# A change to a kernel

A Trainium2 kernel in raw Bass. Each change is traced through the code before it is run; then its result is given, and at the end why.

## The inputs

From the reference program:

~~~python
D_MODEL = 2048
BATCH = 1
SEQ = 256
DEPTH = 1
HEAD_DIM = 128
ROPE_FRAC_DIV = 4
ROPE_DIM = HEAD_DIM // ROPE_FRAC_DIV
ROPE_THETA = 500000.0
DSA_HEADS = 8
DSA_W = DSA_HEADS * HEAD_DIM
DSA_Q_RANK = 512
IDX_HEADS = 16
IDX_DIM = 64
IDX_ROPE_DIM = IDX_DIM // ROPE_FRAC_DIV
IDX_TOPK = 256
IDX_Q_BLOCK = 128
MOBA_HEADS = 8
MOBA_W = MOBA_HEADS * HEAD_DIM
MOBA_BLOCK = 256
MOBA_TOPK = 3
MOBA_Q_BLOCK = 32
MEM_LEN = 256
MEM_HEADS = 4
MEM_HEAD_DIM = 128
MEM_W = MEM_HEADS * MEM_HEAD_DIM
D_FF = 4 * D_MODEL
EPS = 1e-6
IN_SIZES = (DSA_Q_RANK, DSA_W, DSA_W, IDX_DIM, IDX_HEADS, MOBA_W, MOBA_W, MOBA_W, D_MODEL, D_MODEL)
IN_COLS = DSA_Q_RANK + 2 * DSA_W + IDX_DIM + IDX_HEADS + 3 * MOBA_W + 2 * D_MODEL
N_HEADS = D_MODEL // HEAD_DIM
N_FOX_HEADS = N_HEADS // 2
N_NSA_HEADS = N_HEADS - N_FOX_HEADS
NSA_GROUP = 4
NSA_KV_HEADS = N_NSA_HEADS // NSA_GROUP
D_MIX = (N_FOX_HEADS + N_NSA_HEADS) * HEAD_DIM
CMP_BLOCK = 32
CMP_STRIDE = 16
SLC_BLOCK = 64
SLC_TOPK = 16
def setup_inputs(seed=0):
    out = dict(first_inputs(seed))
    for name, value in second_inputs(seed + 1).items():
        if name != "x":
            out[name + "_2"] = value
    return out
def setup_inputs(seed=0):
    import zlib
    import numpy as np
    out = dict(_drawn_inputs(seed))
    spreads = {}
    factors = {'g_mix': 3.197,
     'g_cq': 4.022,
     'g_mem_q': 8.0,
     'g_mem_kv': 8.0,
     'g_ff': 2.864,
     'attn_norm_2': 4.362,
     'fox_q_norm_2': 8.0,
     'fox_k_norm_2': 8.0,
     'nsa_q_norm_2': 8.0,
     'cmp_k_norm_2': 8.0,
     'slc_k_norm_2': 8.0,
     'win_k_norm_2': 8.0,
     'cmp_pos_k_2': 30.991,
     'cmp_pos_v_2': 21.368,
     'ffn_norm_2': 4.322}
    for name, (base, spread) in spreads.items():
        noise = np.random.default_rng([zlib.crc32(name.encode()), seed]).standard_normal(out[name].shape)
        drawn = base * np.exp(spread * noise) if base else spread * noise
        out[name] = __import__('jax').numpy.asarray(drawn.astype(out[name].dtype))
    for name, factor in factors.items():
        out[name] = (out[name] * factor).astype(out[name].dtype)
    return out
~~~

## The kernel

This version passes the check below. Parts that the changes do not touch are left out, as marked.

~~~python
from contextlib import ExitStack
import numpy as np
import concourse.bass as bass
from concourse import mybir
F32 = mybir.dt.float32
F32R = mybir.dt.float32r
I32 = mybir.dt.int32
ALU = mybir.AluOpType
ACT = mybir.ActivationFunctionType
AX = mybir.AxisListType
P = 128
SEQ = 256
NT = SEQ // P
D = 2048
KT = D // P
CH = 512
HD = 128
EPS = 1e-6
NEG = -1e30
FAR = 1e33
TAKEN = -3.0e38
SCALE = HD ** -0.5
TOPK = min(256, SEQ // 4)
IDX_H, IDX_D = 16, 64
W_IDX_SCALE = IDX_H ** -0.5 * IDX_D ** -0.5
ROPE_HALF = 16
THETA = 500000.0
FF = 8192
FF2 = 5632
RING = 4
GROUP = 2 * CH
CMP_N, CMP_STRIDE, CMP_LEN = 15, 16, 32
CMP_W = 2 * (CMP_N + 1)
NSA_HEADS, KV_HEADS = 8, 2
SLOPES = [2.0 ** (-8.0 * (h + 1) / NSA_HEADS) for h in range(NSA_HEADS)]
MAGIC = 12582912.0
TWO_PI = (6.28125, float(np.float32(2 * np.pi - 6.28125) - np.float32(2 * np.pi - 6.28125) % np.float32(2.0 ** -20)))
TWO_PI = TWO_PI + (2 * np.pi - TWO_PI[0] - TWO_PI[1],)
PI_IN = 3.1415925
CQ, KA, VA, KIDX, QB, KB, VB, GLA, GLB = 0, 512, 1536, 2560, 2640, 3664, 4688, 5712, 7760
QF, KF, VF, FG, QN, KC, KS, KW, GT = 0, 1024, 2048, 3072, 3080, 4104, 4616, 5128, 5640
NSA_SHARES = (6, 13, 12, 9, 9, 9)
VA_PART, VF_PART = 368, 352
G_ROWS = {"g_mix": 0, "g_mem_q": 16, "g_mem_kv": 32, "g_ff": 48, "attn_norm_2": 64, "ffn_norm_2": 80,
          "g_cq": 96, "fox_q_norm_2": 100, "fox_k_norm_2": 101, "nsa_q_norm_2": 102, "cmp_k_norm_2": 103,
          "slc_k_norm_2": 104, "win_k_norm_2": 105, "g_final": 106}
N_GROWS = 122
NORMED = {"hnorm", "kv"}
def gemm(w, row0, col0, kt, src, k0=0, width=CH, need=(), rows=False, step=(0, 0), cols2=None, kind="gemm", gk=2, **more):
    return dict(w=w, row0=row0, col0=col0, kt=kt, src=src, k0=k0, n=width, need=need, rows=rows, step=step,
                cols2=cols2, kind=kind, gk=gk, count=8 if kind == "cmp" else kt // gk, **more)
def groups_of(c):
    return [("G", dict(chunk=c, i=i)) for i in range(c["count"])]
def weave(c, side=(), start=1):
    main, side = groups_of(c), list(side)
    slots = len(main) - start + 1
    out, done = [], 0
    for i, item in enumerate(main):
        out.append(item)
        if i + 1 >= start:
            want = -(-len(side) * (i + 2 - start) // slots)
            out += side[done:want]
            done = want
    out += side[done:] + [("H" if c.get("ev") in NORMED else "E", c)]
    return [x for item in out for x in (item if isinstance(item, list) else [item])]
def lead(c, steps, ahead=2):
    out = list(steps[:ahead])
    for i, item in enumerate(groups_of(c)):
        out += [item] + list(steps[ahead + i:ahead + i + 1])
    return out + [("E", c)]
def squares(m, c=None, of="x"):
    return ("Q", dict(of=of, m=m, rows=c or dict(r_fixed=0)))
def turn(src, col, to, k, rows, **more):
    return ("T", dict(src=src, col=col, to=to, k=k, rows=rows, **more))
def turns(c, to, k, **more):
    return [turn("stage", 2 * i * P, to, k + 2 * i, c, **more) for i in range(2)]
def filled(steps):
    return [(what["k"], what) for _, what in steps]
def attention(units):
    out, m, values = [], len(units), []
    for i in range(m + 2):
        one, two = [], []
        if 1 <= i <= m:
            one.append(("N", units[i - 1]))
            two.append(("P", dict(unit=units[i - 1], slot=(i - 1) % 3)))
        if i < m:
            one.append(("S", units[i]))
        if i >= 2:
            values.append(("O", dict(units=[units[i - 2]], slots=[(i - 2) % 3], k=units[i - 2]["k"])))
            two.append(values[-1])
        out += [x for x in (one, two) if x]
    return out, values
def nsa_attention(units):
    out, m, values = [], len(units), []
    for i in range(m + 1):
        one, two = [], []
# ... lines 97 to 107 left out
    return out, values
def cut(steps, n, weights=None):
    weights = weights or [1] * n
    ends = [sum(weights[:i]) * len(steps) // sum(weights) for i in range(n + 1)]
    return [steps[a:b] for a, b in zip(ends, ends[1:])]
def plan():
    rows_x = dict(r_fixed=0)
    xt = [turn("x", 2 * i * P, "A", 2 * i, rows_x, gain="g_mix") for i in range(8)]
    seq = [("init", {}), ("V", dict(which=0))]
    def w_in(col, ev, **more):
        return gemm("w_in", 0, col, KT, "A", ev=ev, rstd="h", **more)
    cq = gemm("w_in", 0, CQ, KT, "A", need=filled(xt), ev="cq", rstd="h", rows=True)
# ... lines 120 to 149 left out
    steps, o_dsa = attention(dsa)
    part = cut(steps, 2)
# ... lines 152 to 155 left out
    steps, o_moba = attention(moba)
    part = cut(steps, 4)
    part[0] = turns(qb[1], "qb", 4, scale=SCALE) + part[0]
# ... lines 159 to 163 left out
    pend, merged = [], []
# ... lines 165 to 168 left out
        pend = [turn("sa", i * CH + 2 * k * P, "A", 4 * i + 2 * k, yb) for k in range(2)]
# ... lines 170 to 181 left out
    steps, o_mem = attention([dict(kind="mem", q="qm", kk="km", v="vm", h=h, kh=h, k=h) for h in range(4)])
# ... lines 183 to 189 left out
    pend = hf[4:6] + [squares(3, mo[3])] + hf[6:]
    def up(i, half, **more):
        return gemm("w_ff1", 0, (2 * i + half) * CH, KT, "A", ev="relu2", rstd="h", step=(0, 2 * CH), rows=True, **more)
# ... lines 193 to 210 left out
    seq = [("load_gain", {})]
    distances = [("distances", dict(part=i)) for i in range(8)]
    down = [gemm("w_ff2", (turns_ff - 1) * 2 * CH, m * CH, 8, "B", 0, need=filled(ta2 + tb) if m < 2 else (),
                 ev="addx", off=m * CH, rows=True) for m in range(4)]
    xt = [turn("x", 2 * i * P, "A", 2 * i, down[i // 2], gain="attn_norm_2", nth=i + 1) for i in range(8)]
    twice = [("twice", dict(m=m, rows=down[m])) for m in range(4)]
    (a0, a1, a2, a3), (b0, b1, b2, b3) = groups_of(down[0]), groups_of(down[1])
    seq += [a0, b0, tb[0], a1, tb[1], b1, distances[0], a2, distances[1], a3, ("E", down[0]), b2, distances[2], b3, ("E", down[1])]
    seq += weave(down[2], [squares(0, down[0])] + xt[:2] + [distances[3], twice[0]], 1)
    seq += weave(down[3], [squares(1, down[1]), xt[2], squares(2, down[2]), xt[3]] + distances[4:6] + [xt[4], twice[1]], 1)
    pend = [squares(3, down[3])] + [xt[5], distances[6], twice[2], xt[6], distances[7], xt[7], twice[3]]
    def w_in2(col, ev, **more):
        return gemm("w_in_2", 0, col, KT, "A", ev=ev, rstd="h", **more)
    busy = dict(rows=True, busy=True)
    qn = [w_in2(QN + i * CH, "hnorm", heads=4, **busy) for i in range(2)]
    kc, ks, kw = w_in2(KC, "plain", **busy, need=filled(xt)), w_in2(KS, "kv", to="vs", **busy), w_in2(KW, "kv", to="vw", **busy)
    cmp = gemm(("cmp_w_k_2", "cmp_w_v_2"), 0, 0, 0, "B", 0, kind="cmp", ev="cmp", **busy)
    squeeze = groups_of(cmp)
    seq += weave(kc, pend + [("rstd", dict(of="x", name="f")), ("rstd", dict(of="x2", name="h"))], 2)
    renorm = [("renorm", dict(m=m)) for m in range(4)]
    tkc, tvc = turn("stage", 0, "kc", 0, kc), turn("stage", 2 * P, "vc", 0, kc)
    blocks = [("blocks", dict(of=of, i=i, src=t[1])) for of, t in (("kc", tkc), ("vc", tvc)) for i in range(2)]
    seq += weave(qn[0], [tkc, blocks[0], tvc, blocks[1]] + blocks[2:], 4)
    tqn = turns(qn[0], "qn", 0, scale=SCALE, hgain="nsa_q_norm_2")
    seq += weave(ks, [("E", qn[0]), squeeze[0], renorm[0], squeeze[1], tqn[0], renorm[1], tqn[1], squeeze[2]], 1)
    seq += weave(kw, [("E", ks), renorm[2], squeeze[3], renorm[3], turn("stage", 0, "ks", 0, ks, hgain="slc_k_norm_2"), squeeze[4]], 1)
    seq += weave(qn[1], [("E", kw), squeeze[5], squeeze[6], turn("stage", 0, "kw", 0, kw, hgain="win_k_norm_2"), squeeze[7]], 1)
    vf_cut = [0, VF_PART, 2 * VF_PART]
    vf = [w_in2(VF + off, "value", width=VF_PART, to="vf", off=off) for off in vf_cut[:2]]
    fg = w_in2(VF + vf_cut[2], "fg", width=FG + 32 - VF - vf_cut[2], cols2=(FG + 8 - VF - vf_cut[2], GT), off=vf_cut[2], busy=True)
    tq = turns(qn[1], "qn", 4, scale=SCALE, hgain="nsa_q_norm_2")
    seq += weave(fg, [[("E", qn[1]), ("E", cmp)], ("T", dict(src="kcmp", col=0, to="kcmp", k=0, rows=cmp, one=True))], 1)
    cum = [("C", dict(which=0)), ("C", dict(which=1))]
    units = []
    for h in range(NSA_HEADS):
        kh = h // (NSA_HEADS // KV_HEADS)
        units += [dict(kind="cmp", q="qn", kk="kcmp", v="vcmp", h=h, kh=0, g=kh, b=0),
                  dict(kind="alibi", q="qn", kk="ks", v="vs", h=h, kh=kh, b=1),
                  dict(kind="alibi", q="qn", kk="kw", v="vw", h=h, kh=kh, b=2)]
    steps, o_nsa = nsa_attention(units)
    part = cut(steps, 6, NSA_SHARES)
    seq += weave(vf[0], [("gates", {})] + part[0] + tq, 2)
    seq += weave(vf[1], cum + part[1], 1)
    pend = []
    late = []
    for m, (name, col, i, gain, scale) in enumerate((("qf", QF, 0, "fox_q_norm_2", SCALE), ("kf", KF, 0, "fox_k_norm_2", None),
                                                     ("qf", QF, 1, "fox_q_norm_2", SCALE), ("kf", KF, 1, "fox_k_norm_2", None))):
        c = w_in2(col + i * CH, "hnorm", heads=4, rows=True)
        seq += weave(c, late + part[2 + m] + pend, 1)
        pend = turns(c, name, 4 * i, hgain=gain, scale=scale)
        late = [("E", c)]
    steps, o_fox = attention([dict(kind="fox", q="qf", kk="kf", v="vf", h=h, kh=h, k=h) for h in range(8)])
    part = cut(late + steps[:4] + pend + steps[4:], 4, (2, 5, 5, 5))
    for i in range(4):
        c = gemm("w_out_2", 1024, i * CH, 8, "B", 8, need=[(k - 8, o) for k, o in filled(o_nsa)] if i == 0 else (), ev="addx", off=i * CH)
        seq += weave(c, part[i], 1)
    pend, hf = [], []
    for i in range(4):
        wf = gemm("w_out_2", 0, i * CH, 8, "B", 0, need=filled(o_fox) if i == 0 else (), ev="addx", off=i * CH, rows=True)
        seq += weave(wf, pend, 3)
        pend = [turn("x", i * CH + 2 * k * P, "A", 4 * i + 2 * k, wf, gain="ffn_norm_2") for k in range(2)]
        hf += pend
        pend = [squares(i, wf)] + pend
    def gate(i, **more):
        return gemm("w_gate_2", 0, i * CH, KT, "A", ev="silu", rstd="h", step=(0, CH), **more)
    def up2(i):
        return gemm("w_up_2", 0, i * CH, KT, "A", ev="glu", rstd="h", step=(0, CH), rows=True)
# ... lines 278 to 287 left out
    seq, stores = list(tg), []
# ... lines 289 to 295 left out
COUNTS = "gcjurs"
def number(segments):
    n = dict.fromkeys(COUNTS, 0)
    groups, landed, out = [], [0] * RING, []
    def take(what, key):
        what[key], what["ref_" + key] = n[key], n[key]
        n[key] += 1
        return what
# ... lines 304 to 359 left out
WHOLE = {"plain", "glu", "addx", "hnorm", "kv"}
STAGED = {"cq", "rope", "ropei", "idx", "plain", "hnorm", "kv", "relu2"}
class Turn:
    def __init__(self, i=0, per=None):
        per = per or dict.fromkeys(COUNTS, 0)
        self.g, self.r, self.i = i * per["g"], i * per["r"], i
        self.lo = i * (per["g"] // RING)
        self.landed = i * (per["g"] // RING * 16)
        self.c2, self.j2 = i * (per["c"] // 2), i * (per["j"] // 2)
def wait(eng, sem, n, moved=0):
    if n > 0 or not isinstance(moved, int):
        assert n > 0
        eng.wait_ge(sem, n + moved)
def two_blocks(nc, a, out):
    segments, groups = number(plan())
    ctx = ExitStack()
    with ctx:
        def sb(name, shape, dt=F32):
            return ctx.enter_context(nc.sbuf_tensor(name, shape, dt))
        def sem(name):
            return ctx.enter_context(nc.semaphore(name))
        xres = sb("xres", [P, NT, D])
# ... lines 382 to 387 left out
        stage = sb("stage", [P, 2, NT, CH])
# ... lines 389 to 404 left out
        sm = sb("small", [P, 512])
# ... lines 406 to 409 left out
        bank = [ctx.enter_context(nc.psum_tensor(f"bank{i}", [P, 512], F32)) for i in range(8)]
        prod_bank, aux_bank, s_bank = bank[0:4], bank[4:6], bank[6:8]
        at = {}
        def small(name, n):
            at[name] = (at["_end"], at["_end"] + n) if "_end" in at else (0, n)
            at["_end"] = at[name][1]
            assert at["_end"] <= 512
        for name, n in (("ss", 8), ("rstd_h", 2), ("half_h", 2), ("rstd_mem", 2), ("rstd_cq", 2), ("ss_cq", 2), ("ms", 16), ("y", 16),
                        ("t1", 16), ("hss", 16), ("hrstd", 16), ("nmax", 4), ("rsum", 4), ("rinv", 4), ("top", 8),
                        ("w_idx", 32), ("ang", 32), ("turns", 32), ("red", 32), ("sin_in", 32), ("logit", 16), ("e16", 16),
                        ("logf", 16), ("gate", 48), ("cum_q", 16), ("posf", 2), ("bias", 8), ("ss2", 8), ("rstd_f", 2), ("rm", 4)):
            small(name, n)
        def s_(name, lo=0, hi=None):
            b, e = at[name]
            return sm[:, b + lo:(e if hi is None else b + hi)]
        def part(name, off, *shape):
            n = int(np.prod(shape))
            v = heads[:, off:off + n]
            return v.rearrange("p (a b) -> p a b", a=shape[0]) if len(shape) == 2 else v
        qk = {"ka": part("ka", 0, 8, SEQ), "qa": part("qa", 2048, 8, SEQ), "kb": part("kb", 4096, 8, SEQ),
# ... lines 430 to 438 left out
        k_cmp = heads[0:CMP_W, 5312:5440]
        cmp_junk = heads[0:CMP_W, 5440:5568]
# ... lines 441 to 445 left out
        x_first, first_hi, turned_hi = sem("x_first"), sem("first_hi"), sem("turned_hi")
# ... lines 447 to 449 left out
        chunk_out = [sem("chunk_out0"), sem("chunk_out1")]
        aux_done = sem("aux_done")
        aux_out = [sem("aux_out0"), sem("aux_out1")]
        rows_ready = sem("rows_ready")
        scores_done, row_max_ready, exp_done, probs_ready = map(sem, ("scores_done", "row_max_ready", "exp_done", "probs_ready"))
        squared, head_squared = sem("squared"), sem("head_squared")
        weighted, weighted_squared, cmp_out = sem("weighted"), sem("weighted_squared"), sem("cmp_out")
# ... lines 457 to 460 left out
        dve_step, act_step, pool_step = sem("dve_step"), sem("act_step"), sem("pool_step")
# ... lines 462 to 464 left out
        def pt_of(unit, slot):
            return pt_sb[:, unit["u"] % 2 * 512:unit["u"] % 2 * 512 + 512] if unit["kind"] == "mem" else pt_sb[:, slot * 3 * P:(slot + 1) * 3 * P]
# ... lines 467 to 482 left out
        def walk(eng, visit, name):
            for items, reps, per in segments:
                if reps == 1:
                    for kind, what in items:
                        visit(kind, what, Turn())
                else:
                    with eng.Fori(0, reps) as i:
                        turn = Turn(i, per)
                        for kind, what in items:
                            visit(kind, what, turn)
        block = ctx.enter_context(nc.Block())
        @block.sync
        def _(sp):
            def load_x(m):
                cols = slice(m * CH + (0 if m else 2 * P), (m + 1) * CH)
                sp.dma_start(xres[:, :, cols], a["x"][0, :, cols].rearrange("(t p) c -> p t c", p=P)).then_inc(x_landed[m], 16)
            vectors = []
            for name, rows in (("g_cq", 4), ("g_mem_q", KT), ("g_mem_kv", KT), ("g_ff", KT), ("attn_norm_2", KT), ("ffn_norm_2", KT),
                               ("fox_q_norm_2", 1), ("fox_k_norm_2", 1), ("nsa_q_norm_2", 1), ("cmp_k_norm_2", 1), ("slc_k_norm_2", 1),
                               ("win_k_norm_2", 1), ("g_final", KT)):
                v = a[name].rearrange("(k p) -> k p", p=P) if name == "g_final" else a[name].rearrange("a (k p) -> (a k) p", p=P)
                vectors.append((g_rows[G_ROWS[name]:G_ROWS[name] + rows, :], v))
            for i, name in enumerate(("cmp_pos_k_2", "cmp_pos_v_2")):
                vectors.append((p_rows[32 * i:32 * i + 32, :], a[name][0]))
            vectors.append((posi[:, :], a["positions"].rearrange("a (t p) -> p (a t)", p=P)))
            vectors.append((s_("bias"), a["fox_forget_bias_2"][0].partition_broadcast(P)))
            assert len(vectors) == SMALL_LOADS
            def visit(kind, what, turn):
                if kind == "G":
                    g, s = what["g"], what["g"] % RING
                    if g >= RING:
                        wait(sp, lo_ready, g - RING + 1, turn.g)
                    c = what["chunk"]
                    for (lo, hi), src, mode in weights(c, what["i"], turn):
                        if mode == "l":
                            dst = raw[:, s, :].rearrange("p (l e) -> p l e", l=8)
                        else:
                            dst = raw[:, s, 0:c["gk"] * c["n"]].rearrange("p (k n) -> p k n", k=c["gk"])[:, :, lo:hi]
                            src = src.rearrange("(k p) n -> p k n", p=P)
                        sp.dma_start(dst, src).then_inc(w_landed[s], 16)
                    if g < 4:
                        load_x(g)
                    for dst, src in vectors[3 * (g - 3):3 * (g - 2)] if g >= 3 else ():
                        sp.dma_start(dst, src, allow_slow_non_contiguous=True).then_inc(small_landed, 16)
                elif kind == "load_mem":
                    j = what["after_j"]
                    wait(sp, aux_done, j + 1)
                    for t in range(NT):
                        sp.dma_start(val["mem"][:, t, :], a["mem"][0, t * P:(t + 1) * P, :]).then_inc(mem_landed, 16)
                elif kind == "load_gain":
                    sp.dma_start(gain_rows, a["g_final"].partition_broadcast(P)).then_inc(gain_landed, 16)
                elif kind == "store":
                    m, c = what["m"], what["rows_c"]
                    wait(sp, chunk_out[c % 2], c // 2 + 1)
                    for t in range(NT):
                        sp.dma_start(out[0, t * P:(t + 1) * P, m * CH:(m + 1) * CH], xres[:, t, m * CH:(m + 1) * CH]).then_inc(stored, 16)
            walk(sp, visit, "sp")
            sp.wait_ge(stored, 16 * NT * D // CH)
        @block.gpsimd
        def _(pool):
            n = [0]
            def step(ins):
                ins.then_inc(pool_step, 1)
                n[0] += 1
                pool.wait_ge(pool_step, n[0])
            step(nc.gpsimd.memset(ident[:, :], 0.0))
            nc.gpsimd.affine_select(out=ident[:, :], in_=ident[:, :], pattern=[[-1, P]], compare_op=ALU.not_equal, fill=1.0,
                                    base=0, channel_multiplier=1).then_inc(consts_ready, 1)
            step(nc.gpsimd.memset(causal[:, :], 0.0))
            for lo in (0, 2 * P):
                step(nc.gpsimd.affine_select(out=causal[:, lo:lo + P], in_=causal[:, lo:lo + P], pattern=[[-1, P]],
                                             compare_op=ALU.is_ge, fill=NEG, base=0, channel_multiplier=1))
            step(nc.gpsimd.memset(tri_ones[:, :], 1.0))
            step(nc.gpsimd.affine_select(out=tri_ones[:, 0:P], in_=tri_ones[:, 0:P], pattern=[[1, P]],
                                         compare_op=ALU.is_ge, fill=0.0, base=0, channel_multiplier=-1))
            freq = (np.float32(THETA) ** (-np.arange(ROPE_HALF, dtype=np.float32) * np.float32(2.0 / (2 * ROPE_HALF)))).astype(np.float32)
            for i in range(ROPE_HALF):
                ins = nc.gpsimd.memset(inv[:, i:i + 1], float(freq[i]))
            ins.then_inc(consts_ready, 1)
            def distances(part):
                if part == 0:
                    step(nc.gpsimd.iota(iota_i[:, 0:P], pattern=[[-1, P]], base=0, channel_multiplier=1))
                    step(nc.gpsimd.iota(iota_i[:, P:3 * P], pattern=[[-1, 2 * P]], base=P, channel_multiplier=1))
                elif part == 1:
                    step(nc.gpsimd.tensor_copy(dist, iota_i))
                elif part == 2:
                    for lo in (0, 2 * P):
                        step(nc.gpsimd.affine_select(out=dist[:, lo:lo + P], in_=dist[:, lo:lo + P], pattern=[[-1, P]],
                                                     compare_op=ALU.is_ge, fill=FAR, base=0, channel_multiplier=1))
                elif part == 3:
                    step(nc.gpsimd.iota(iota_i[:, 0:CMP_W], pattern=[[P, NT], [-CMP_STRIDE, CMP_W // 2]], base=-(CMP_LEN - 1), channel_multiplier=1))
                    step(nc.gpsimd.memset(misc[:, 3 * P:4 * P], FAR))
                elif part == 4:
                    step(nc.gpsimd.memset(misc[:, 4 * P:5 * P], 0.0))
                    for g in range(KV_HEADS):
                        step(nc.gpsimd.memset(seen_cmp[:, g, :, CMP_W // 2 * g:CMP_W // 2 * (g + 1)], 1.0))
                elif part == 5:
                    for g in range(KV_HEADS):
                        step(nc.gpsimd.tensor_copy(dist_cmp[:, g, :, CMP_W // 2 * g:CMP_W // 2 * (g + 1)], iota_i[:, 0:CMP_W].rearrange("p (t n) -> p t n", t=NT)))
                else:
                    v, fill = ((dist_cmp, FAR), (seen_cmp, 0.0))[part - 6]
                    for g in range(KV_HEADS):
                        v_g = v[:, g, :, CMP_W // 2 * g:CMP_W // 2 * (g + 1)]
                        ins = nc.gpsimd.affine_select(out=v_g, in_=v_g, pattern=[[P, NT], [-CMP_STRIDE, CMP_W // 2]], compare_op=ALU.is_ge,
                                                      fill=fill, base=-(CMP_LEN - 1), channel_multiplier=1)
                        if part == 7 and g == KV_HEADS - 1:
                            ins.then_inc(alibi_ready, 1)
                        else:
                            step(ins)
            past = [0]
            def visit(kind, what, turn):
                if kind == "G":
                    past[0] = what["g"] + 1
                elif kind == "distances":
                    if what["part"] == 0:
                        wait(pool, lo_ready, past[0])
                        wait(pool, group_done, past[0])
                    distances(what["part"])
            walk(pool, visit, "pool")
        @block.scalar
        def _(act_e):
            def load_x(lo, hi, landed):
                act_e.dma_start(xres[:, :, lo:hi], a["x"][0, :, lo:hi].rearrange("(t p) c -> p t c", p=P)).then_inc(landed, 16)
            act_e.dma_start(g_rows[0:KT, :], a["g_mix"].rearrange("a (k p) -> (a k) p", p=P)).then_inc(gmix_landed, 16)
            load_x(0, 2 * P, x_first)
            n, rstds, xs, sums, normed, twices = [0], [0], [0], [0], [], [0]
            def step(ins):
                ins.then_inc(act_step, 1)
                n[0] += 1
                act_e.wait_ge(act_step, n[0])
            def head_squares(c):
                heads = c.get("heads", 2)
                act_e.wait_ge(group_done, c["end"])
                act_e.wait_ge(rstd_ready, rstds[0])
                act_e.wait_ge(squared, sums[0])
                act_e.wait_ge(weighted_squared, twices[0])
                if normed:
                    act_e.wait_ge(head_squared, len(normed))
# ... lines 621 to 629 left out
            def round_group(g, turn):
                s, w = g % RING, groups[g]["width"]
                wait(act_e, w_landed[s], groups[g]["landed"], turn.landed)
                if g >= RING:
                    wait(act_e, group_done, g - RING + 1, turn.g)
                nc.scalar.activation(whi[:, s, 0:w], raw[:, s, 0:w], ACT.Copy).then_inc(hi_ready, 1)
            def first_turn(j):
                act_e.wait_ge(aux_done, j + 1)
                for kk in range(2):
                    k = 2 * (j - 1) + kk
                    ins = nc.scalar.activation(act["A"][0][:, k * SEQ:(k + 1) * SEQ], aux_bank[j % 2][:, kk * SEQ:(kk + 1) * SEQ], ACT.Copy,
                                               scale=gains[:, k:k + 1])
                ins.then_inc(first_hi, 1)
# ... lines 643 to 648 left out
            def leave(c, turn):
                ev = c["ev"]
                if ev not in ("gate", "silu"):
                    return
                wait(act_e, group_done, c["end"], turn.g)
                wait(act_e, rstd_ready, rstds[0])
                if ev == "silu" and c["c"] >= 2:
                    wait(act_e, chunk_out[(c["c"] + 1) % 2], (c["c"] + 1) // 2, turn.c2)
                for t in range(NT):
                    src = prod_bank[c["c"] % 2 * 2 + t][:, :]
                    if ev == "gate":
                        ins = nc.scalar.activation(val[c["to"]][:, t, c["off"]:c["off"] + CH], src, ACT.Tanh, scale=s_("half_h", t, t + 1))
                    else:
                        ins = nc.scalar.activation(stage[:, 0, t, :], src, ACT.Silu, scale=s_("rstd_h", t, t + 1))
                ins.then_inc(chunk_out[c["c"] % 2], 1)
            def visit(kind, what, turn):
                if kind == "G":
                    if what["g"] + RING - 1 < len(groups):
                        round_group(what["g"] + RING - 1, turn)
                elif kind == "E":
                    leave(what, turn)
                elif kind == "H":
                    head_squares(what)
                elif kind == "twice":
                    m = what["m"]
                    act_e.wait_ge(weighted, m + 1)
                    act_e.wait_ge(squared, sums[0])
                    for t in range(NT):
                        ins = nc.scalar.activation(act_junk[:, :], stage[:, m % 2, t, :], ACT.Square, accum_out=s_("ss2", 4 * t + m, 4 * t + m + 1))
                        if t == 0:
                            step(ins)
                    ins.then_inc(weighted_squared, 1)
                    twices[0] += 1
                elif kind == "gates":
                    act_e.wait_ge(forget_in, 1)
                    step(nc.scalar.activation(s_("e16"), s_("e16"), ACT.Exp, scale=-1.0))
                    nc.scalar.activation(s_("e16"), s_("e16"), ACT.Ln, bias=1.0).then_inc(forget_act, 1)
                    nc.scalar.activation(s_("gate"), s_("gate"), ACT.Tanh, scale=0.5).then_inc(gate_act, 1)
                elif kind == "rope":
                    act_e.wait_ge(angle_ready, 1)
# ... lines 689 to 692 left out
                elif kind == "Q":
# ... lines 694 to 696 left out
                    elif "r_fixed" in what["rows"]:
                        if m == 0:
                            act_e.wait_ge(x_first, 16)
                        act_e.wait_ge(x_landed[m], 16)
                    else:
# ... lines 702 to 708 left out
                    if twices[0]:
                        act_e.wait_ge(weighted_squared, twices[0])
                    for t in range(NT):
                        ins = nc.scalar.activation(act_junk[:, :], val[what["of"]][:, t, m * CH:(m + 1) * CH], ACT.Square,
# ... lines 713 to 742 left out
        def _(pe):
            buf_j, val_c, pt_j, seen, mem_units = {}, {}, {}, set(), []
            def aux_wait(j):
                if j not in seen:
                    seen.add(j)
                    pe.wait_ge(aux_out[j % 2], j // 2 + 1)
# ... lines 749 to 777 left out
            def warm(n):
                for _ in range(n):
                    pe.matmul(s_bank[0][:, 0:P], ident[:, :], ident[:, :], start=True, stop=True)
            def visit(kind, what, turn):
# ... lines 782 to 823 left out
                elif kind == "T":
                    if "r_fixed" in what["rows"]:
                        if what["src"] == "x":
                            pe.wait_ge(x_landed[what["col"] // CH] if what["col"] else x_first, 16)
                        else:
                            pe.wait_ge(mem_landed, 16 * NT)
# ... lines 830 to 832 left out
                    else:
                        wait(pe, rows_ready, what["rows_r"], turn.r)
                    if what["src"] == "kcmp":
                        ins = pe.transpose(b[:, 0:CMP_W], k_cmp, ident[0:CMP_W, 0:CMP_W])
# ... lines 837 to 891 left out
        def _(dve):
            n, base, xs, rests, seen, normed = [0], [0], [0], [0], [-1], [0]
            v_e = nc.vector
            def step(ins):
                ins.then_inc(dve_step, 1)
                n[0] += 1
                dve.wait_ge(dve_step, base[0] + n[0])
            def rsqrt(to, ss, m, dim):
                ms, y, t1 = s_("ms", 0, m), s_("y", 0, m), s_("t1", 0, m)
                step(v_e.tensor_scalar(ms, ss, 1.0 / dim, EPS, ALU.mult, ALU.add))
                step(v_e.tensor_scalar(newton_i[:, 0:m], ms.bitcast(I32), 1, None, ALU.logical_shift_right))
                step(v_e.tensor_scalar(y.bitcast(I32), newton_i[:, 0:m], -1.0, float(0x5F3759DF), ALU.mult, ALU.add))
                for i in range(3):
                    step(v_e.tensor_tensor(t1, y, y, ALU.mult))
                    step(v_e.scalar_tensor_tensor(t1, t1, -0.5, ms, ALU.mult, ALU.mult))
                    step(v_e.scalar_tensor_tensor(to if i == 2 else y, t1, 1.5, y, ALU.add, ALU.mult))
            def rest_to(last, turn):
                while rests[0] <= min(last, len(groups) - 1):
                    g = rests[0]
                    s, w = g % RING, groups[g]["width"]
                    wait(dve, hi_ready, g + 1, turn.g)
                    v_e.tensor_tensor(wlo[:, s, 0:w], raw[:, s, 0:w], whi[:, s, 0:w].bitcast(F32), ALU.subtract).then_inc(lo_ready, 1)
                    rests[0] += 1
            def ahead(more=0):
                rest_to(seen[0] + 3 + more, Turn())
            def rope(v, heads, half, tr, last):
                tmp = scratch[:, 0:NT * heads * 2 * half].rearrange("p (t h d) -> p t h d", t=NT, h=heads)
                shape = [P, NT, heads, half]
                v_e.tensor_tensor(tmp[:, :, :, 0:half], v[:, :, :, half:2 * half], tr[:, 1, :, 0:half].unsqueeze(2).broadcast_to(shape), ALU.mult)
                step(v_e.tensor_tensor(tmp[:, :, :, half:], v[:, :, :, 0:half], tr[:, 1, :, half:2 * half].unsqueeze(2).broadcast_to(shape), ALU.mult))
                rot = v[:, :, :, 0:2 * half]
                step(v_e.tensor_tensor(rot, rot, tr[:, 0].unsqueeze(2).broadcast_to([P, NT, heads, 2 * half]), ALU.mult))
                ins = v_e.tensor_tensor(rot, rot, tmp, ALU.add)
                if last is None:
                    step(ins)
                else:
                    ins.then_inc(last, 1)
            def head_norm(c, heads, b, r):
                ahead()
                normed[0] += 1
                dve.wait_ge(head_squared, normed[0])
                if heads == 2:
                    for t in range(NT):
                        v_e.tensor_scalar(val[c["to"]][:, t, :], b[t][:, 2 * HD:4 * HD], r[t], None, ALU.mult)
                rsqrt(s_("hrstd", 0, NT * heads), s_("hss", 0, NT * heads), NT * heads, HD)
                ahead(1)
                for t in range(NT):
                    hr = s_("hrstd", heads * t, heads * (t + 1))
                    ins = v_e.tensor_scalar(hr, hr, r[t], None, ALU.mult)
                step(ins)
                for t in range(NT):
                    v, to = (x.rearrange("p (h d) -> p h d", h=heads) for x in (b[t][:, 0:heads * HD], stage[:, c["s"] % 2, t, 0:heads * HD]))
                    hr = s_("hrstd", heads * t, heads * (t + 1)).unsqueeze(2).broadcast_to([P, heads, HD])
                    ins = v_e.tensor_tensor(to, v, hr, ALU.mult)
                ins.then_inc(chunk_out[c["c"] % 2], 1)
# ... lines 947 to 949 left out
                step(v_e.tensor_copy(s_("posf"), posi[:, :]))
                ang, k, red, half_in = s_("ang"), s_("turns"), s_("red"), s_("sin_in")
                for t in range(NT):
                    ins = v_e.tensor_scalar(ang[:, 16 * t:16 * t + 16], inv[:, :], s_("posf", t, t + 1), None, ALU.mult)
# ... lines 954 to 974 left out
            def compressed(c):
                dve.wait_ge(group_done, c["end"])
                for bb, to in zip(s_bank, (k_cmp, v_cmp)):
                    step(v_e.tensor_copy(cmp_junk, bb[CMP_W:2 * CMP_W, 0:P]))
                    step(v_e.tensor_tensor(cmp_junk, bb[0:CMP_W, P:2 * P], cmp_junk, ALU.add))
                    ins = v_e.tensor_tensor(to, bb[0:CMP_W, 0:P], cmp_junk, ALU.add)
                    if to is k_cmp:
                        step(ins)
                ins.then_inc(cmp_out, 1)
                ahead()
                dve.wait_ge(cmp_out, 1)
                step(v_e.tensor_tensor_reduce(cmp_junk, k_cmp, k_cmp, 1.0, 0.0, ALU.mult, ALU.add, s_("hss", 0, 1)[0:CMP_W]))
                rsqrt(s_("hrstd", 0, 1), s_("hss", 0, 1), 1, HD)
                v_e.tensor_scalar(k_cmp, k_cmp, s_("hrstd", 0, 1)[0:CMP_W], None, ALU.mult).then_inc(rows_ready, 1)
            def leave(c, turn):
                ev = c["ev"]
                if ev == "cmp":
                    compressed(c)
                    return
                par = c["c"] % 2
                out_sem, out_n = chunk_out[par], c["c"] // 2 + 1
                b = [prod_bank[par * 2 + t][:, 0:c["n"]] for t in range(NT)]
                r = [s_("rstd_" + c["rstd"], t, t + 1) for t in range(NT)] if "rstd" in c else None
# ... lines 998 to 1006 left out
                def scaled(dst, lo, hi, final=True):
                    for t in range(NT):
                        ins = v_e.tensor_scalar(dst[t], b[t][:, lo:hi], r[t], None, ALU.mult)
                    if final:
                        ins.then_inc(out_sem, 1)
                if ev in ("cq", "rope", "ropei", "idx", "plain"):
# ... lines 1013 to 1020 left out
                    if ev == "cq":
                        for t in range(NT):
                            v = stage[:, s, t, :]
                            ins = v_e.tensor_tensor_reduce(scratch[:, :], v, v, 1.0, 0.0, ALU.mult, ALU.add, s_("ss_cq", t, t + 1))
                            if t == 0:
                                step(ins)
                        ins.then_inc(rows_ready, 1)
                        dve.wait_ge(rows_ready, c["r"])
                        rsqrt(s_("rstd_cq"), s_("ss_cq"), NT, CH)
                    elif ev == "rope":
# ... lines 1031 to 1033 left out
                    elif ev == "idx":
                        w = s_("w_idx").rearrange("p (t h) -> p t h", t=NT)
                        step(v_e.tensor_scalar(w, stage[:, s, :, IDX_D:IDX_D + IDX_H], W_IDX_SCALE, None, ALU.mult))
                        rope(stage[:, s, :, 0:IDX_D].unsqueeze(2), 1, ROPE_HALF // 2, trig8, None)
                        v_e.tensor_copy(stage[:, s, :, IDX_D:2 * IDX_D], stage[:, s, :, 0:IDX_D]).then_inc(rows_ready, 1)
                elif ev == "hnorm":
                    head_norm(c, c["heads"], b, r)
# ... lines 1041 to 1049 left out
                elif ev == "yb":
# ... lines 1051 to 1055 left out
                    ga, gb = (val[x][:, :, c["off"]:c["off"] + CH] for x in ("sa", "sb"))
                    v_e.tensor_tensor(ga, ga, gb, ALU.add).then_inc(rows_ready, 1)
                elif ev == "addx":
                    for t in range(NT):
# ... lines 1060 to 1062 left out
                elif ev == "relu2":
# ... lines 1064 to 1066 left out
                    wait(dve, out_sem, out_n, turn.c2)
                    v_e.tensor_tensor(stage[:, s], stage[:, s], stage[:, s], ALU.mult).then_inc(rows_ready, 1)
                elif ev == "glu":
                    wait(dve, chunk_out[(c["c"] + 1) % 2], (c["c"] + 1) // 2, turn.c2)
# ... lines 1071 to 1078 left out
                        ins = v_e.scalar_tensor_tensor(z[:, 8 * t:8 * t + 8], b[t][:, w:w + 8], r[t], s_("bias"), ALU.mult, ALU.add)
# ... lines 1080 to 1082 left out
            def turned(what, turn):
# ... lines 1084 to 1109 left out
                if what["src"] == "kcmp":
                    g = G_ROWS["cmp_k_norm_2"]
                    v_e.tensor_scalar(qk["kcmp"][:, 0, :], b[:, 0:CMP_W], gains[:, g:g + 1], None, ALU.mult).then_inc(done, 1)
                    return
                if what["to"] == "kidx":
# ... lines 1115 to 1118 left out
                if what.get("hgain"):
                    g = G_ROWS[what["hgain"]]
                    v_e.tensor_scalar(dst, src, gains[:, g:g + 1], scale, ALU.mult, ALU.mult).then_inc(done, 1)
                else:
                    v_e.tensor_scalar(dst, src, scale, None, ALU.mult).then_inc(done, 1)
            def biased(what):
                u, kind, h = what["u"], what["kind"], what["h"]
# ... lines 1126 to 1140 left out
                        ins = v_e.scalar_tensor_tensor(v[:, lo:hi], b[:, lo:hi], s_("cum_q", 8 * t + h, 8 * t + h + 1), causal[:, lo:hi],
                                                       ALU.add, ALU.add)
# ... lines 1143 to 1165 left out
            def blocks(what):
                of, half = ("kc", "vc").index(what["of"]), what["i"]
                src, e0 = qk[what["of"]], CMP_LEN * of + CMP_STRIDE * half
                dve.wait_ge(aux_out[what["src"]["j"] % 2], what["src"]["j"] // 2 + 1)
                to = scratch[:, :].rearrange("p (g n l) -> p g n l", g=KV_HEADS, l=CMP_STRIDE)
                v_e.memset(to[:, :, CMP_N], 0.0)
# ... lines 1172 to 1178 left out
                v_e.tensor_tensor(lo, scratch[:, :], hi.bitcast(F32), ALU.subtract).then_inc(blocks_ready, 1)
                dve.wait_ge(blocks_ready, 2 * of + half + 1)
            def visit(kind, what, turn):
                if kind == "G":
                    seen[0] = what["g"]
                    rest_to(what["g"] + (2 if what["g"] else 1), turn)
                elif kind == "gates":
                    gt = s_("gate")
                    dve.wait_ge(forget_act, 1)
                    v_e.scalar_tensor_tensor(s_("logf"), s_("logit"), 0.0, s_("e16"), ALU.min, ALU.subtract).then_inc(logs_ready, 1)
                    dve.wait_ge(gate_act, 1)
                    step(v_e.tensor_scalar(gt, gt, 0.5, 0.5, ALU.mult, ALU.add))
                elif kind == "twice":
# ... lines 1192 to 1195 left out
                    if m >= 2:
                        dve.wait_ge(weighted_squared, m - 1)
                    for t in range(NT):
                        ins = v_e.tensor_tensor(stage[:, m % 2, t, :], xres[:, t, cols], gain_rows[:, cols], ALU.mult)
# ... lines 1200 to 1227 left out
                elif kind == "C":
# ... lines 1229 to 1232 left out
                    else:
                        v_e.tensor_copy(s_("cum_q"), b[:, 0:16]).then_inc(done, 1)
                        dve.wait_ge(done, what["j"] // 2 + 1)
                elif kind == "X":
# ... lines 1237 to 1269 left out
                    step(v_e.tensor_reduce(s_("rm", 0, 2), ss.rearrange("p (t m) -> p t m", t=NT), AX.X, ALU.add))
                    if of == "x2":
                        for _ in range(2):
                            step(v_e.tensor_tensor(s_("rm", 0, 2), s_("rm", 0, 2), s_("rstd_f"), ALU.mult))
# ... lines 1274 to 1285 left out
                        ins = v_e.scalar_tensor_tensor(x, x, s_("rstd_f", t, t + 1), gain_rows[:, m * CH:(m + 1) * CH], ALU.mult, ALU.mult)
# ... lines 1287 to 1313 left out
SMALL_LOADS = 17
def spans(unit):
    if unit["kind"] == "cmp":
        return [(0, CMP_W), (CMP_W, 2 * CMP_W)]
    return [(0, SEQ), (SEQ, 2 * SEQ)] if unit["kind"] == "mem" else [(0, P), (P, 3 * P)]
def transposed(unit):
    if unit["kind"] == "cmp":
        return [(0, CMP_W, 0), (CMP_W, 2 * CMP_W, P)]
    if unit["kind"] == "mem":
        return [(0, P, 0), (2 * P, 3 * P, P), (P, 2 * P, 2 * P), (3 * P, 4 * P, 3 * P)]
    return [(0, P, 0), (P, 2 * P, P), (2 * P, 3 * P, 2 * P)]
_INS = ["x", "mem", "positions", "g_mix", "w_in", "g_cq", "w_uq", "w_iq", "w_dsa_o", "w_moba_o", "w_out", "g_mem_q", "g_mem_kv",
# ... lines 1326 to 1328 left out
def kernel(**inputs):
# ... lines 1330 to 1333 left out
    for name in _INS:
        v = np.ascontiguousarray(inputs[name])
        arrays["in_" + name] = v
        aps[name] = nc.dram_tensor("in_" + name, v.shape, mybir.dt.from_np(v.dtype), kind="ExternalInput").ap()
    out = nc.dram_tensor("out_y", (1, SEQ, D), F32, kind="ExternalOutput").ap()
# ... lines 1339 to 1342 left out
~~~

## The check

Each version is built for the chip and then run in the instruction-level simulator with its race detector on. The run must end, and the outputs must be finite and agree with the reference within bounds. A version can fail by a data race, a semaphore race, a deadlock, NaN or inf, wrong values, a read of memory that it has not written, or a refusal by the build. The simulator fills memory that was never written with NaN and refuses most reads of bytes that still belong to an earlier tile. The race detector takes semaphore waits and drains, with what follows from them, as order. Queue order serves between TensorE's matmuls and transposes, except in the row-tile case below; on another engine it does not order a compute instruction's write after an earlier compute instruction's read, whatever the distance. It also counts as data races, when nothing orders them, two engines on one PSUM bank and 32-partition quadrant, reads included; two matmuls from different row tiles of one tiling mode into one bank and quadrant; and two Pool instructions in which different Q7 cores both read or both write the same 16 partitions, the cores being counted from each operand's start partition. A wait on an engine's compute instruction covers its earlier compute instructions. Most reads of SBUF or PSUM bytes last written under another tensor's name are refused, padding included.

## Change 1, to the kernel above

~~~diff
--- before.py
+++ after.py
@@ -218,7 +218,8 @@
     seq += [a0, b0, tb[0], a1, tb[1], b1, distances[0], a2, distances[1], a3, ("E", down[0]), b2, distances[2], b3, ("E", down[1])]
     seq += weave(down[2], [squares(0, down[0])] + xt[:2] + [distances[3], twice[0]], 1)
     seq += weave(down[3], [squares(1, down[1]), xt[2], squares(2, down[2]), xt[3]] + distances[4:6] + [xt[4], twice[1]], 1)
-    pend = [squares(3, down[3])] + [xt[5], distances[6], twice[2], xt[6], distances[7], xt[7], twice[3]]
+    pend = [squares(3, down[3]), xt[5], distances[6], twice[2], twice[3], xt[6], ("rstd", dict(of="x", name="f")), distances[7],
+            xt[7], ("rstd", dict(of="x2", name="h"))]
     def w_in2(col, ev, **more):
         return gemm("w_in_2", 0, col, KT, "A", ev=ev, rstd="h", **more)
     busy = dict(rows=True, busy=True)
@@ -226,20 +227,20 @@
     kc, ks, kw = w_in2(KC, "plain", **busy, need=filled(xt)), w_in2(KS, "kv", to="vs", **busy), w_in2(KW, "kv", to="vw", **busy)
     cmp = gemm(("cmp_w_k_2", "cmp_w_v_2"), 0, 0, 0, "B", 0, kind="cmp", ev="cmp", **busy)
     squeeze = groups_of(cmp)
-    seq += weave(kc, pend + [("rstd", dict(of="x", name="f")), ("rstd", dict(of="x2", name="h"))], 2)
+    seq += weave(kc, pend, 1)
     renorm = [("renorm", dict(m=m)) for m in range(4)]
     tkc, tvc = turn("stage", 0, "kc", 0, kc), turn("stage", 2 * P, "vc", 0, kc)
     blocks = [("blocks", dict(of=of, i=i, src=t[1])) for of, t in (("kc", tkc), ("vc", tvc)) for i in range(2)]
     seq += weave(qn[0], [tkc, blocks[0], tvc, blocks[1]] + blocks[2:], 4)
     tqn = turns(qn[0], "qn", 0, scale=SCALE, hgain="nsa_q_norm_2")
-    seq += weave(ks, [("E", qn[0]), squeeze[0], renorm[0], squeeze[1], tqn[0], renorm[1], tqn[1], squeeze[2]], 1)
-    seq += weave(kw, [("E", ks), renorm[2], squeeze[3], renorm[3], turn("stage", 0, "ks", 0, ks, hgain="slc_k_norm_2"), squeeze[4]], 1)
-    seq += weave(qn[1], [("E", kw), squeeze[5], squeeze[6], turn("stage", 0, "kw", 0, kw, hgain="win_k_norm_2"), squeeze[7]], 1)
+    seq += weave(ks, [("E", qn[0]), squeeze[0], renorm[0], squeeze[1], tqn[0], squeeze[2], renorm[1], tqn[1], squeeze[3]], 1)
+    seq += weave(kw, [("E", ks), renorm[2], squeeze[4], renorm[3], squeeze[5], turn("stage", 0, "ks", 0, ks, hgain="slc_k_norm_2"), squeeze[6]], 1)
+    seq += weave(qn[1], [("E", kw), squeeze[7], ("E", cmp), turn("stage", 0, "kw", 0, kw, hgain="win_k_norm_2")], 1)
     vf_cut = [0, VF_PART, 2 * VF_PART]
     vf = [w_in2(VF + off, "value", width=VF_PART, to="vf", off=off) for off in vf_cut[:2]]
     fg = w_in2(VF + vf_cut[2], "fg", width=FG + 32 - VF - vf_cut[2], cols2=(FG + 8 - VF - vf_cut[2], GT), off=vf_cut[2], busy=True)
     tq = turns(qn[1], "qn", 4, scale=SCALE, hgain="nsa_q_norm_2")
-    seq += weave(fg, [[("E", qn[1]), ("E", cmp)], ("T", dict(src="kcmp", col=0, to="kcmp", k=0, rows=cmp, one=True))], 1)
+    seq += weave(fg, [("E", qn[1]), ("T", dict(src="kcmp", col=0, to="kcmp", k=0, rows=cmp, one=True))], 1)
     cum = [("C", dict(which=0)), ("C", dict(which=1))]
     units = []
     for h in range(NSA_HEADS):
@@ -256,11 +257,11 @@
     for m, (name, col, i, gain, scale) in enumerate((("qf", QF, 0, "fox_q_norm_2", SCALE), ("kf", KF, 0, "fox_k_norm_2", None),
                                                      ("qf", QF, 1, "fox_q_norm_2", SCALE), ("kf", KF, 1, "fox_k_norm_2", None))):
         c = w_in2(col + i * CH, "hnorm", heads=4, rows=True)
-        seq += weave(c, late + part[2 + m] + pend, 1)
+        seq += weave(c, part[2 + m][:2] + late + part[2 + m][2:] + pend, 1)
         pend = turns(c, name, 4 * i, hgain=gain, scale=scale)
         late = [("E", c)]
     steps, o_fox = attention([dict(kind="fox", q="qf", kk="kf", v="vf", h=h, kh=h, k=h) for h in range(8)])
-    part = cut(late + steps[:4] + pend + steps[4:], 4, (2, 5, 5, 5))
+    part = cut(steps[:2] + late + steps[2:4] + pend + steps[4:], 4, (2, 5, 5, 5))
     for i in range(4):
         c = gemm("w_out_2", 1024, i * CH, 8, "B", 8, need=[(k - 8, o) for k, o in filled(o_nsa)] if i == 0 else (), ev="addx", off=i * CH)
         seq += weave(c, part[i], 1)
@@ -493,6 +494,7 @@
         block = ctx.enter_context(nc.Block())
         @block.sync
         def _(sp):
+            sp.dma_start(xres[:, :, 0:2 * P], a["x"][0, :, 0:2 * P].rearrange("(t p) c -> p t c", p=P)).then_inc(x_first, 16)
             def load_x(m):
                 cols = slice(m * CH + (0 if m else 2 * P), (m + 1) * CH)
                 sp.dma_start(xres[:, :, cols], a["x"][0, :, cols].rearrange("(t p) c -> p t c", p=P)).then_inc(x_landed[m], 16)
@@ -601,10 +603,7 @@
             walk(pool, visit, "pool")
         @block.scalar
         def _(act_e):
-            def load_x(lo, hi, landed):
-                act_e.dma_start(xres[:, :, lo:hi], a["x"][0, :, lo:hi].rearrange("(t p) c -> p t c", p=P)).then_inc(landed, 16)
             act_e.dma_start(g_rows[0:KT, :], a["g_mix"].rearrange("a (k p) -> (a k) p", p=P)).then_inc(gmix_landed, 16)
-            load_x(0, 2 * P, x_first)
             n, rstds, xs, sums, normed, twices = [0], [0], [0], [0], [], [0]
             def step(ins):
                 ins.then_inc(act_step, 1)
@@ -673,6 +672,8 @@
                     m = what["m"]
                     act_e.wait_ge(weighted, m + 1)
                     act_e.wait_ge(squared, sums[0])
+                    if twices[0]:
+                        act_e.wait_ge(weighted_squared, twices[0])
                     for t in range(NT):
                         ins = nc.scalar.activation(act_junk[:, :], stage[:, m % 2, t, :], ACT.Square, accum_out=s_("ss2", 4 * t + m, 4 * t + m + 1))
                         if t == 0:
~~~

### Trace

1. Hunks in order.
 - a) `pend` of the second block: `twice[3]` moves to just after `twice[2]`, and both `rstd` items move inside it. This touches `stage`, `ss`, `ss2`, `rm`, `rstd_f`, `rstd_h`, `weighted`, `weighted_squared`.
 - b) `weave(kc, pend, 1)`: start 2 becomes 1. This touches the order of `xt` turns into buffer "A".
 - c) The squeeze groups move earlier, and `("E", cmp)` moves from the `fg` weave into the `qn[1]` weave. This touches `s_bank`, `k_cmp`, `v_cmp`, `cmp_junk`, `hss`, `hrstd`, `ms`, `y`, `t1`, `cmp_out`, `rows_ready`.
 - d) The `late` evacuations now come after two attention steps, in four chunks and in the fox part.
 - e) The first x load moves from the ScalarE queue to SP, on the same `x_first`.
 - f) `twice` on ScalarE gains a wait on `weighted_squared`.

2. Hunk a and b, placement. `kc` has 16/2 = 8 groups, 10 side items and slots = 8. The wants are 2, 3, 4, 5, 7, 8, 9, 10.
 After G0: squares 3, xt5. After G1: distances 6. After G2: twice2. After G3: twice3. After G4: xt6 and rstd f. After G5: distances 7. After G6: xt7. After G7: rstd x2.
 Is each tile turned before its group? Group i takes k tiles 2i and 2i+1, so G5 needs xt5, G6 needs xt6 and G7 needs xt7. Each is listed earlier, and `need=filled(xt)` carries the turns. The lo parts up to G7 are out by the visit of G5 (`what["g"] + 2`) at the latest, so VectorE reaches xt7 without needing G7 finished. No cycle appears here.

3. Hunk a, `stage` and `act_junk`. VectorE's twice3 writes `stage[:, 1]` after `dve.wait_ge(weighted_squared, m - 1)` = 2, which means twice1 was read. On ScalarE, twice2 and twice3 both write `act_junk`; the new wait `weighted_squared >= twices[0]` (3 at twice3) orders those writes.
 Does `rstd` of x2 still follow rstd f and all four ss2 columns? Both appear in that order, after twice3; the rstd waits are partly left out. `rm` is multiplied by `rstd_f` only in the later one.

4. Hunk c, the `ks` and `kw` weaves. `ks` has 9 items, with wants 2, 3, 4, 5, 6, 7, 8, 9; squeeze0 to squeeze3 stay in rising order. `kw` has 7 items; squeeze4 to squeeze6 follow. All eight accumulate in order and squeeze7 is in `qn[1]`, so `s_bank` sees the same sequence of groups. The body of `group` is left out.

5. Hunk c, the `qn[1]` weave. Side = [E kw, squeeze7, E cmp, T kw], 8 groups, slots 8. The wants ceil(4(i+1)/8) are 1, 1, 2, 2, 3, 3, 4, 4.
 The order is: G0, E kw, G1, G2, squeeze7, G3, G4, E cmp, G5, G6, T kw, G7, H qn1. G4 to G7 are consecutive in g; call them x, x+1, x+2, x+3.
 Does E cmp see finished sums? It waits `group_done, c["end"]`, and squeeze7 precedes G3, so PE can reach that count. The reads of `s_bank` close there.

6. The small columns in `compressed`. It writes `s_("hss", 0, 1)[0:CMP_W]` with `tensor_tensor_reduce`, and then `rsqrt(..., s_("hss", 0, 1), 1, HD)` reads `hss` column 0 on all 128 partitions. `hss` is also what `head_norm` reads as the head sums, which `head_squares` makes on ScalarE before it raises `head_squared` (the writing lines are left out, but `head_norm` waits on that semaphore before the read).
 In the old order E cmp followed E qn1, so the next ScalarE writer of `hss` was the H of the first `qf` chunk, many groups later. Now H qn1 is that next writer. What orders it after the VectorE accesses of E cmp?

7. Waits of `head_squares(qn1)` that are printed: `group_done >= c["end"]` (x+4), `rstd_ready`, `squared`, `weighted_squared`, and `head_squared >= len(normed)`. The last four concern earlier work. `group_done` for G7 could carry order only through what PE waited on, chiefly the lo parts from VectorE.

8. VectorE by hand around E cmp. At G4, `rest_to(x + 2)` makes the lo of G5 and G6. Then `compressed` runs the s_bank sums, increments `cmp_out`, and calls `ahead()`: `rest_to(seen[0] + 3)` = x+3, so the lo of G7 goes out and increments `lo_ready`.
 Only afterwards come `dve.wait_ge(cmp_out, 1)`, the reduce into `hss`, and `rsqrt`. At the visit of G5, `rest_to(x + 3)` finds nothing left. At G6 it makes x+4, the first group of `fg`. So every lo needed for G7 precedes the `hss` accesses.

9. Other chains into H qn1.
 - ScalarE's own roundings reach g = x+6 at G7. They wait on `w_landed`; SP's load of x+6 waits `lo_ready >= x+3`, which is the lo of x+2, earlier than `hss`. Their `group_done` wait is x+3, no later.
 - PE's T kw needs the kw rows, from E kw, before E cmp. Its aux bank was freed by the turn two before it (tqn1, with ks one before), also earlier than E cmp.
 - The T of `kcmp`, which needs the last increment of `compressed` (`rows_ready`), stands in the `fg` weave after H qn1.
 - A left-out wait on the previous normed chunk's output would cover kw, whose `chunk_out` increment precedes E cmp on VectorE. Lines 621 to 629 are partly unseen. The moved item leaves that text unchanged, and the old order gave no cause for a cmp wait there.

10. So on the printed lines the ScalarE write of `hss` for qn1 and VectorE's write and read of `hss` column 0 are unordered. The Trainium skill's architecture page says engines run in parallel and meet only through semaphores. PE can finish G5, G6 and G7 while VectorE runs the steps of `rsqrt`. If ScalarE wins, the cmp sum is also corrupted, or the first head's sum in qn1 is overwritten on 32 partitions.

11. `cmp_out` and `rows_ready`: is the added earlier increment a semaphore fault? Each has a single increment here on one engine in program order; numbering is left out in `number`. No visible fault.

12. Hunk d. E of a chunk comes two attention steps later. The next chunk uses the other pair of `prod_bank` (`c % 2`), and the following H stands at the end of that weave, after E. The turns in `pend` still follow `late`. The printed lines show no cycle, though `nsa_attention` is left out.

13. Hunk e. The same bytes and the same 16 increments on `x_first`; SP issues it first with no wait in front. `load_x(0)` writes the columns from 2P on, which are disjoint. The removed ScalarE load had no waits. Legal from SP.

14. Weighing: hunks a, b, d, e and f hold on the printed lines. Moving E cmp ahead of H qn1 puts two engines on `hss` with no printed order, because `ahead()` releases the last lo before the column is used. The forecast is a data race on `small`, columns `hss`, between ScalarE's head squares for `qn[1]` and VectorE's `compressed`, unless an unseen wait in `head_squares` orders them.

Verdict before the run: it fails with a data race (chance of passing: 24 in 100).

### Result

The version failed with a data race.

~~~text
RaceCondition: Single-core race (core 0)
WRITE(small) without proper synchronization with prior op READ(small) which is DVE instruction #1540, but this WRITE is only synchronized with DVE instructions through #1537.
Prior Instruction I-14557 : DVE TensorScalarPtr wait:S[dve_step]>=381 out=[dt.float32@small_set+18:[[512, 128], [1, 1]]] in=[dt.float32@small_set+66:[[512, 128], [1, 1]], 0.0078125, 0.000001] op0=AluOpType.mult reverse0=False op1=AluOpType.add reverse1=False apply_transpose=False is_tensor_scalar_addr=False is_scalar_tensor_tensor=False is_tensor_tensor_scan=False negate_second_output=False  update:S[dve_step]++1
Current Instruction I-3117 : ACT Activation wait:S[chunk_out0]>=48 out=[dt.float32@act_junk_set:[[512, 128], [1, 128]], dt.float32@small_set+66:[[512, 128], [1, 1]]] in=[dt.float32@bank2_set:[[512, 128], [1, 128]], 0, dt.float32@small_set+8:[[512, 128], [1, 1]], 0] func=ActivationFunctionType.Square 
~~~

## Trying a fix

Steps 6 to 10 found it: DVE #1540 is the first `rsqrt` read of `hss` column 0 (`small_set+66`), I-3117 ScalarE's square into it, synchronized only through #1537. Giving `compressed` DVE-only `ss_cq`, already written on every partition, removes the sharing. `cut` also puts `late` one chunk too late.

~~~diff
--- before.py
+++ after.py
@@ -262,5 +262,5 @@
         late = [("E", c)]
     steps, o_fox = attention([dict(kind="fox", q="qf", kk="kf", v="vf", h=h, kh=h, k=h) for h in range(8)])
-    part = cut(steps[:2] + late + steps[2:4] + pend + steps[4:], 4, (2, 5, 5, 5))
+    part = cut(steps[:2] + late + steps[2:4] + pend + steps[4:], 4, (3, 5, 5, 5))
     for i in range(4):
         c = gemm("w_out_2", 1024, i * CH, 8, "B", 8, need=[(k - 8, o) for k, o in filled(o_nsa)] if i == 0 else (), ev="addx", off=i * CH)
@@ -985,6 +985,6 @@
                 ahead()
                 dve.wait_ge(cmp_out, 1)
-                step(v_e.tensor_tensor_reduce(cmp_junk, k_cmp, k_cmp, 1.0, 0.0, ALU.mult, ALU.add, s_("hss", 0, 1)[0:CMP_W]))
-                rsqrt(s_("hrstd", 0, 1), s_("hss", 0, 1), 1, HD)
+                step(v_e.tensor_tensor_reduce(cmp_junk, k_cmp, k_cmp, 1.0, 0.0, ALU.mult, ALU.add, s_("ss_cq", 0, 1)[0:CMP_W]))
+                rsqrt(s_("hrstd", 0, 1), s_("ss_cq", 0, 1), 1, HD)
                 v_e.tensor_scalar(k_cmp, k_cmp, s_("hrstd", 0, 1)[0:CMP_W], None, ALU.mult).then_inc(rows_ready, 1)
             def leave(c, turn):
~~~

ScalarE's `hss` writes no longer meet `compressed`, and `ss_cq` is dead after the first block on the printed lines. The 21 fox items were cut at 2, leaving `late` in the next `w_out_2` chunk, which reuses its `prod_bank` pair: `ahead(1)` would likely deadlock there. Weight 3 cuts at 3, 9 and 15, so that evacuation stays in the first chunk. Other deferred evacuations stand alone between groups. Left-out waits remain the main risk. Chance of passing: 77 in 100.

The patched version passed the check.

The run confirms a legal order for this build, not on a chip. Moving the cmp sum to `ss_cq` cures the race and keeps `("E", cmp)` early; on the printed lines ScalarE does not use `ss_cq`, and a later use there would need a wait that orders it.

The deadlock was never shown: the `ss_cq` edit was not run with weight 2, and PE's bank wait is left out, so it is a guess. "Other deferred evacuations stand alone" also rests on left-out `nsa_attention`. `ahead(1)` in `head_norm` remains sensitive to placement.

## Why change 1 failed

When one engine writes a scratch column that another engine reads or writes, semaphore waits must order the write after the other engine's earlier accesses. `ahead()` in `compressed` releases the last lo part before that access, so `group_done` does not cover it. In the passing kernel E cmp followed `("E", qn[1])`, whose `head_norm` waits on `head_squared`.

A chip is exposed too (not run): the Trainium skill's architecture page says engines meet only through semaphores and unsynchronised access to the same memory is a real hazard.

The trace in hindsight. The forecast was right, and for the right cause. Steps 6 to 10 decided it, step 8 above all.

Step 8 is false in "makes the lo of G5 and G6": the visit of G3 (x-1) already ran `rest_to(x + 1)`, so G4 makes only the lo of G6 (x+2). The finding stands.

Step 9 guessed at a left-out wait on the previous chunk's output. The message settles it: `chunk_out0` >= 48 fits kw's increment, which precedes E cmp. Steps 4, 11 and 12 leaned partly on left-out code.

Step 1 d) is false in "in four chunks": `late` is empty for the first chunk, so three chunks and the fox part each carry one evacuation. The finding does not rest on it.

Step 12 looked only at the next chunk and did not count the `cut`. With weight 2 the last `late` falls after the first group of the chunk after next, which has the same `prod_bank` parity. No run showed whether that hangs; the patched version avoids it. So step 12's "after E" is false for that last evacuation, and step 14 had no ground to count hunk d among those that hold.

To carry over. When an evacuation moves ahead of another chunk's squares, check each scratch column the two engines share, and find a wait that covers the last access to it, not merely the operand release made earlier in the same routine.
